# Hybrid attention and pooling block followed by a routed expert layer

A Trainium2 kernel in Tile, and a series of changes to it. Each change is traced through the code, then its result is given.

The front half streams weight chunks on the sync queue into units of `wpool`; ScalarE and VectorE split each piece into a high and a low float32r part, and TensorE accumulates their products in banks of `psA`. Norms, attention heads and pooling windows are placed between those steps through `along`, using banks of `psB`. The output projection then gives the residual rows, which `turn_h` transposes and `logits` multiplies by `wr` into the bank `lgp[0]`; the logits decide which of 32 experts serves each token. Each expert gathers at most `C` = 32 rows by one-hot matmuls and reads its weights from a ring of eight units in three pools (experts 0 and 1 in part from single tiles); all but the last add their results into `y`, while a conditional `overflow` block serves tokens beyond 32 per expert. The framework places semaphore waits from the tiles that each instruction reads and writes, and a tile of a tag waits for a slot that an earlier tile has released.

## The inputs

The reference program's inputs, by name, type and shape:

~~~text
x: float32 [1, 256, 2048]
norm1_g: float32 [1, 2048]
w_in: float32 [1, 2048, 4096]
lambda_q1: float32 [1, 64]
lambda_k1: float32 [1, 64]
lambda_q2: float32 [1, 64]
lambda_k2: float32 [1, 64]
subln_g: float32 [1, 128]
pool_w: float32 [1, 4, 256, 256]
pool_scale: float32 [1, 1024]
w_out: float32 [1, 2048, 2048]
norm2_g: float32 [1, 2048]
w_coarse: float32 [1, 2048, 4]
b_coarse: float32 [1, 4]
w_fine: float32 [1, 4, 2048, 8]
b_fine: float32 [1, 4, 8]
w_gate: float32 [1, 32, 2048, 512]
w_up: float32 [1, 32, 2048, 512]
w_down: float32 [1, 32, 512, 2048]
final_norm_g: float32 [2048]
~~~

## The kernel

This version passes the check below. Parts that the changes do not touch are left out, as marked.

~~~python
import math
from contextlib import ExitStack
import concourse.bass as bass
import concourse.tile as tile
from concourse import mybir
from concourse.masks import make_identity
from concourse._compat import with_exitstack
F32 = mybir.dt.float32
F32R = mybir.dt.float32r
BF16 = mybir.dt.bfloat16
I32 = mybir.dt.int32
AF = mybir.ActivationFunctionType
OP = mybir.AluOpType
AX = mybir.AxisListType
P = 128
T = 2
S = 256
D = 2048
KT = D // P
NCK = 512
NH = 8
HD = 64
VD = 128
NG = 4
EG = 8
NE = NG * EG
FF = 512
NR = NG + NE
C = 32
EB = P // C
EPS = 1e-6
GU_ORDER = ([(h, m) for h in range(2) for m in range(2)], [(h, m) for m in range(2) for h in range(2)])
WINDOWS = (2, 4, 8, 16)
LAM_INIT = 0.8 - 0.6 * math.exp(-0.3 * 0)
N1, N2, N3 = 4, 3, 1
UN = 4096
AHEAD = 3
@with_exitstack
def hybrid_block(ctx: ExitStack, tc: tile.TileContext, x, xT, par, lam4d, rbias, w_in, pool_w, w_out, w_out_b,
                 w_gate, w_up, w_down, out):
    nc = tc.nc
    SB = lambda name, side, bufs=1: tc.tile_pool(name=name, bufs=bufs, side=side, reuse_waits="tile")
    const = ctx.enter_context(SB("const", "left"))
    wpool = ctx.enter_context(SB("wpool", "left"))
    mpool = ctx.enter_context(SB("mpool", "left"))
    left = ctx.enter_context(ExitStack())
    right = ctx.enter_context(ExitStack())
    psum = ctx.enter_context(ExitStack())
    def PS(name):
        return psum.enter_context(tc.tile_pool(name=name, bufs=4, space=bass.MemoryType.PSUM, reuse_waits="tile"))
    stage = left.enter_context(SB("stage", "left"))
    front = right.enter_context(SB("front", "right"))
    psA, psB = PS("psA"), PS("psB")
    def bank(name):
        return psB.tile([P, 512], F32, tag="b", name=name)
    def wunit(name):
        return wpool.tile([P, UN], F32, tag="w", name=name, bufs=N1)
    pv = const.tile([P, 4 * KT + KT * NR + 9], F32, name="par")
    nc.scalar.dma_start(pv[:, 0:KT], par[:, 0:KT])
    g1, g2, g2c, gfc = (pv[:, i * KT:(i + 1) * KT] for i in range(4))
    wr = pv[:, 4 * KT:4 * KT + KT * NR].rearrange("p (k c) -> p k c", k=KT)
    psc = pv[:, 4 * KT + KT * NR:4 * KT + KT * NR + 8]
    sg = pv[:, 4 * KT + KT * NR + 8:4 * KT + KT * NR + 9]
    xv = x[0].rearrange("(t p) d -> t p d", p=P)
    views = [w_in[c] for c in (4, 5, 0, 2, 1, 3, 6, 7)] + [w_out[c] for c in range(3)] + [w_out_b[c] for c in range(2)]
    orders = [range(4)] * 8 + [(0, 2, 1, 3)] * 3 + [range(2)] * 2
    def load_chunk(c):
        n = 16 // len(orders[c])
        out, parts_ = [], UN // (n * views[c].shape[2])
        for h in range(0, len(orders[c]), parts_):
            js = orders[c][h:h + parts_]
            u = wunit(f"w{c}_{h}").rearrange("p (k n) -> p k n", k=n * parts_)
            if js[-1] - js[0] == len(js) - 1:
                nc.sync.dma_start(u, views[c][:, n * js[0]:n * js[0] + n * parts_, :])
            for i, j in enumerate(js):
                if js[-1] - js[0] != len(js) - 1:
                    nc.sync.dma_start(u[:, n * i:n * i + n, :], views[c][:, n * j:n * j + n, :])
                out.append(u[:, n * i:n * i + n, :])
        return out
    xraw, chunks = [], {}
    u = None
    for j in range(4):
        xr = front.tile([P, 4, S], F32, tag="t4", name=f"xraw{j}", bufs=4)
        xraw.append(xr)
        if j % 2 == 0:
            u = wunit(f"w0_{j // 2}").rearrange("p (k n) -> p k n", k=8)
            chunks.setdefault(0, []).extend([u[:, 0:4, :], u[:, 4:8, :]])
        v, k0 = views[0][:, 8 * (j // 2):8 * (j // 2) + 8, :], 4 * (j % 2)
        for i in (0, 2):
            nc.sync.dma_start(xr[:, i:i + 2, :], xT[:, 4 * j + i:4 * j + i + 2, :])
            n = 2 if j else 1
            for k in range(i, i + 2, n):
                nc.sync.dma_start(u[:, k0 + k:k0 + k + n, :], v[:, k0 + k:k0 + k + n, :])
    chunks[1] = load_chunk(1)
    xt = wunit("xt").rearrange("p (t d) -> p t d", t=T)
# ... lines 96 to 99 left out
    lam4 = front.tile([P, 4, HD], F32, name="lam4")
    nc.sync.dma_start(lam4, lam4d[None].to_broadcast([P, 4, HD]))
    rb = const.tile([P, NR], F32, name="rb")
    nc.sync.dma_start(rb, rbias.to_broadcast([P, NR]))
    ones_b = const.tile([P, P], BF16, name="ones_b")
    nc.vector.memset(ones_b, 1.0)
    zero_b = front.tile([P, NCK], BF16, tag="k1", name="zero_b")
    nc.vector.memset(zero_b, 0.0)
    def keep_warm(rhs, n, name, stands=None):
        pw_ = bank(name)
        for _ in range(n):
            nc.tensor.matmul(pw_[:, 0:rhs.shape[-1]], ones_b if stands is None else stands, rhs, start=True, stop=True)
    keep_warm(zero_b, 10, "warm0")
    nc.scalar.activation(const.tile([P, 1], F32, tag="root", name="exp0", bufs=2), ones_b[:, 0:1], AF.Exp)
    ident = const.tile([P, P], F32, name="ident")
    make_identity(nc, ident)
    ip = front.tile([P, 3 * P], I32, name="ip")
    negd = front.tile([P, 3 * P], F32, name="negd")
# ... lines 118 to 123 left out
    ones = const.tile([P, P], F32, name="ones")
    nc.vector.memset(ones, 1.0)
    tri_b = const.tile([P, P], BF16, name="tri_b")
    nc.vector.tensor_scalar(tri_b, ip[:, 0:P], 0.0, None, op0=OP.is_ge)
    iota_s = const.tile([P, EB, C], F32, name="iota_s")
    nc.gpsimd.iota(iota_s, pattern=[[0, EB], [1, C]], base=1, channel_multiplier=0,
                   allow_small_or_imprecise_dtypes=True)
    low = const.tile([P, EG, EG], F32, name="low")
# ... lines 132 to 134 left out
    iota_m = const.tile([P, NG], F32, name="iota_m")
    nc.gpsimd.iota(iota_m, pattern=[[1, NG]], base=-NG, channel_multiplier=0,
                   allow_small_or_imprecise_dtypes=True)
    sel = const.tile([P, C], F32, name="sel")
# ... lines 139 to 141 left out
    def rsqrt(pool, dst, ssq, n, tag):
        shp = list(ssq.shape)
        a = pool.tile(shp, F32, tag=tag + "a", name=tag + "a")
        nc.vector.tensor_scalar(a, ssq, 1.0 / n, EPS, op0=OP.mult, op1=OP.add)
        h = pool.tile(shp, I32, tag=tag + "h", name=tag + "h")
        nc.vector.tensor_scalar(h, a.bitcast(I32), 1, None, op0=OP.logical_shift_right)
        nc.vector.tensor_scalar(dst.bitcast(I32), h, -1.0, float(0x5F3759DF), op0=OP.mult, op1=OP.add)
        q = pool.tile(shp, F32, tag=tag + "q", name=tag + "q")
        for _ in range(3):
            nc.vector.tensor_mul(q, dst, dst)
            nc.vector.scalar_tensor_tensor(q, q, -0.5, a, op0=OP.mult, op1=OP.mult)
            nc.vector.scalar_tensor_tensor(dst, q, 1.5, dst, op0=OP.add, op1=OP.mult)
    def rsqrt_of(dst, a, tag):
        q = const.tile(list(a.shape), F32, tag=tag + "q", name=tag + "q", bufs=2)
        root = nc.scalar.activation(q, a, AF.Sqrt)
        nc.vector.reciprocal(dst, q)
        nc.vector.tensor_mul(q, dst, dst)
        nc.vector.scalar_tensor_tensor(q, q, -0.5, a, op0=OP.mult, op1=OP.mult)
        nc.vector.scalar_tensor_tensor(dst, q, 1.5, dst, op0=OP.add, op1=OP.mult)
        return root
    def load_root(after):
        nc.scalar.activation(const.tile([P, 1], F32, tag="root", name="root", bufs=2), after, AF.Sqrt, scale=0.0)
    xhi = [front.tile([P, 8, S], F32R, name=f"xhi{i}") for i in range(2)]
    xlo = [front.tile([P, 8, S], F32R, name=f"xlo{i}") for i in range(2)]
    def split_x(k):
        hi, xk = xhi[k // 8][:, k % 8, :], xraw[k // 4][:, k % 4, :]
        nc.scalar.activation(hi, xk, AF.Copy, scale=g1[:, k:k + 1])
        nc.vector.scalar_tensor_tensor(xlo[k // 8][:, k % 8, :], xk, g1[:, k:k + 1], hi.bitcast(F32),
                                       op0=OP.mult, op1=OP.subtract)
    mhi = [mpool.tile([P, 8, S], F32R, tag="m", name=f"mhi{i}", bufs=4) for i in range(2)]
    mlo = [mpool.tile([P, 8, S], F32R, tag="m", name=f"mlo{i}", bufs=4) for i in range(2)]
# ... lines 173 to 176 left out
    def split(s_):
        c, jj, i = steps[s_]
        if c not in chunks:
            chunks[c] = load_chunk(c)
        u = chunks[c][jj]
        k = u.shape[1] // 4
        hi, lo = (stage.tile([P, NCK], F32R, tag=n, name=f"{n}{s_}", bufs=AHEAD + 1)
                  .rearrange("p (k n) -> p k n", k=k) for n in ("whi", "wlo"))
        w = u[:, i * k:i * k + k, :]
        nc.scalar.copy(hi, w)
        nc.vector.tensor_sub(lo, w, hi.bitcast(F32))
        parts[s_] = hi, lo
    def multiply(s_):
        c, jj, i = steps[s_]
        whi, wlo = parts.pop(s_)
        ks, n = whi.shape[1:]
        first, last = s_ == start[c], s_ == start[c + 1] - 1
        if first:
            accs[c] = [psA.tile([P, NCK], F32, tag="acc", name=f"acc{c}_{t}")[:, 0:n] for t in range(2)]
        for kk in range(ks):
            k = (4 * orders[c][jj] + i) * ks + kk
            st, sp = first and kk == 0, last and kk == ks - 1
            ahi, alo = ((v[k // 8][:, k % 8, :] for v in (xhi, xlo)) if c < 8 else
                        (v[k // 8][:, k % 8, :] for v in (mhi, mlo)))
            if c < 2 or c >= 8:
                for t in range(T):
                    tp = slice(t * P, (t + 1) * P)
                    nc.tensor.matmul(accs[c][t], ahi[:, tp], whi[:, kk, :], start=st, stop=False)
                    nc.tensor.matmul(accs[c][t], ahi[:, tp], wlo[:, kk, :], start=False, stop=False)
                    nc.tensor.matmul(accs[c][t], alo[:, tp], whi[:, kk, :], start=False, stop=sp)
            else:
                for ct in range(4):
                    o = accs[c][ct // 2][:, ct % 2 * S:ct % 2 * S + S]
                    wh, wl = whi[:, kk, ct * P:(ct + 1) * P], wlo[:, kk, ct * P:(ct + 1) * P]
                    for l, r, b, e in ((wh, ahi, st and ct % 2 == 0, False), (wh, alo, False, False),
                                       (wl, ahi, False, sp)):
                        nc.tensor.matmul(o, l, r, start=b, stop=e, skip_group_check=True)
    along = [[] for _ in range(len(steps) + 1)]
    def at(step):
        def add(f):
            along[step].append(f)
            return f
        return add
    ssq1 = const.tile([P, T], F32, tag="ss", name="ssq1")
    ssq1p = const.tile([P, T, 4], F32, tag="ssq", name="ssq1p")
    rstd1 = const.tile([P, T], F32, tag="rstd", name="rstd1")
    rrow = front.tile([P, S], F32, name="rrow")
    rrow2 = rrow[:, None, :].to_broadcast([P, 2, S])
    nlam = const.tile([P, 1], F32, name="nlam")
    inv = front.tile([P, 16], F32, name="inv")
    def x_squares(t):
        for n in range(4):
            cs = slice(n * NCK, (n + 1) * NCK)
            nc.scalar.activation(xt[t][:, cs], xt[t][:, cs], AF.Square, accum_out=ssq1p[:, t, n:n + 1])
# ... lines 231 to 233 left out
    def _():
        nc.vector.tensor_reduce(ssq1, ssq1p, axis=AX.X, op=OP.add)
        rsqrt(const, rstd1, ssq1, D, "n")
        dg = front.tile([P, T, P], F32, tag="k1", name="dg")
        for t in range(T):
            nc.vector.tensor_scalar(dg[:, t, :], ident, rstd1[:, t:t + 1], None, op0=OP.mult)
        evac_v(0)
        @at(32)
        def _():
            prr = bank("prr")
            nc.tensor.matmul(prr[:, 0:S], ones, dg.rearrange("p t s -> p (t s)"), start=True, stop=True)
            nc.vector.tensor_copy(rrow, prr[:, 0:S])
    vt = front.tile([P, T, 8 * VD], F32, name="vt")
    def evac_v(c):
        for t in range(T):
            nc.vector.tensor_scalar(vt[:, t, c * NCK:(c + 1) * NCK], accs[c][t], rstd1[:, t:t + 1], None,
                                    op0=OP.mult)
    at(32)(lambda: evac_v(1))
    @at(36)
    def _():
        lj, ls = lam4[:, 0::2, :], const.tile([P, 2], F32, name="ls")
        nc.vector.tensor_mul(lj, lj, lam4[:, 1::2, :])
        nc.vector.tensor_reduce(ls, lj, axis=AX.X, op=OP.add)
        nc.scalar.activation(ls, ls, AF.Exp)
        nc.vector.tensor_sub(nlam, ls[:, 1:2], ls[:, 0:1])
        nc.vector.tensor_scalar(nlam, nlam, LAM_INIT, None, op0=OP.subtract)
        nc.vector.tensor_scalar(sg, sg, 1.0 - LAM_INIT, None, op0=OP.mult)
        nc.vector.tensor_tensor(wr, wr, g2c[:, :, None].to_broadcast([P, KT, NR]), op=OP.mult)
        nc.gpsimd.iota(inv, pattern=[[1, 16]], base=1, channel_multiplier=0, allow_small_or_imprecise_dtypes=True)
        nc.vector.reciprocal(inv, inv)
    rng = (slice(0, P), slice(P, 3 * P))
    qk, heads, sums = {}, {}, {}
    def evac_qk(c, i):
        d = qk[c, i] = front.tile([P, 4, S], F32, tag="t4", name=f"{'qk'[i]}{c}", bufs=4)
        for j in range(2):
            a = accs[2 + 2 * c + i][j].rearrange("p (c s) -> p c s", c=2)
            if i == 0:
                nc.vector.scalar_tensor_tensor(d[:, 2 * j:2 * j + 2, :], a, HD ** -0.5, rrow2,
                                               op0=OP.mult, op1=OP.mult)
            else:
                nc.vector.tensor_tensor(d[:, 2 * j:2 * j + 2, :], a, rrow2, op=OP.mult)
    def scores(h):
        c = h // 4
        if h % 4 == 0:
            heads[c] = front.tile([P, 4, T, VD], F32, tag="t4", name=f"o{c}", bufs=4)
            sums[c] = front.tile([P, 4, T], F32, tag="ss", name=f"ss{c}", bufs=2)
        q, k = (qk[c, i][:, h % 4, :] for i in range(2))
        s = front.tile([P, 2, 3 * P], F32, tag="s", name=f"s{h}", bufs=2)
# ... lines 282 to 289 left out
        nm = front.tile([P, 2, 2], F32, tag="nm", name=f"nm{h}", bufs=2)
        sm = front.tile([P, 2, 2], F32, tag="sm", name=f"sm{h}", bufs=2)
# ... lines 292 to 304 left out
    def turn(h):
        s = qk.pop(("s", h))
        pa = bank(f"pa{h}")
        for i in range(3):
            nc.tensor.transpose(pa[:, i * P:(i + 1) * P], s[:, 0, i * P:(i + 1) * P], ident)
        aT = qk["a", h] = front.tile([P, 3 * P], F32, tag="aT", name=f"aT{h}", bufs=2)
        nc.scalar.copy(aT, pa[:, 0:3 * P])
    def values(h):
        aT, o, ss = qk.pop(("a", h)), heads[h // 4][:, h % 4], sums[h // 4][:, h % 4, :]
        po = bank(f"po{h}").rearrange("p (t n) -> p t n", t=4)
        hc = slice(h * VD, (h + 1) * VD)
        nc.tensor.matmul(po[:, 0, :], aT[:, 0:P], vt[:, 0, hc], start=True, stop=True)
        nc.tensor.matmul(po[:, 1, :], aT[:, P:2 * P], vt[:, 0, hc], start=True, stop=False)
        nc.tensor.matmul(po[:, 1, :], aT[:, 2 * P:3 * P], vt[:, 1, hc], start=False, stop=True)
        nc.vector.tensor_copy(o, po[:, 0:T, :])
        sq = front.tile([P, VD], F32, tag="sq", name=f"sq{h}", bufs=2)
        for t in range(T):
            nc.scalar.activation(sq, o[:, t, :], AF.Square, accum_out=ss[:, t:t + 1])
    def put_mixed(k, ps, scale):
        hi = mhi[k // 8][:, k % 8, :]
        nc.scalar.activation(hi, ps, AF.Copy, scale=scale)
        nc.vector.scalar_tensor_tensor(mlo[k // 8][:, k % 8, :], ps, scale, hi.bitcast(F32),
                                       op0=OP.mult, op1=OP.subtract)
    def sub_norm(c):
        rs = front.tile([P, 4, T], F32, tag="rs", name=f"rs{c}", bufs=2)
        rsqrt(front, rs, sums[c], VD, "sub")
        nc.vector.tensor_tensor(heads[c], heads[c], rs[:, :, :, None].to_broadcast([P, 4, T, VD]), op=OP.mult)
    def heads_out(c):
        for i in range(4):
            pm = bank(f"pm{c}{i}")
            for t in range(T):
                nc.tensor.transpose(pm[:, t * P:(t + 1) * P], heads[c][:, i, t, :], ident)
            put_mixed(4 * c + i, pm[:, 0:S], sg)
# ... lines 338 to 349 left out
    def windows(gi):
        w, acc = WINDOWS[gi], accs[6 + gi // 2][gi % 2]
        ug = front.tile([P, 2, 16 + S], F32, tag="ug", name=f"ug{gi}", bufs=2)
        nc.vector.memset(ug[:, :, 0:16], 0.0)
        nc.vector.tensor_tensor(ug[:, :, 16:], acc.rearrange("p (c s) -> p c s", c=2), rrow2, op=OP.mult)
        cur, n = ug, 1
        while n < w:
            lo = 16 - (w - 2 * n)
            nxt = front.tile([P, 2, 16 + S], F32, tag="win", name=f"win{gi}_{n}", bufs=2)
            nc.vector.tensor_add(nxt[:, :, lo:], cur[:, :, lo:], cur[:, :, lo - n:16 + S - n])
            cur, n = nxt, 2 * n
        pd = pools[gi] = front.tile([P, 2, S], F32, tag="pd", name=f"pd{gi}", bufs=2)
        nc.vector.scalar_tensor_tensor(pd[:, :, w:], cur[:, :, 16 + w:], 1.0 / w, ug[:, :, 16 + w:],
                                       op0=OP.mult, op1=OP.subtract)
        nc.vector.tensor_mul(pd[:, :, 0:w], cur[:, :, 16:16 + w], inv[:, None, 0:w].to_broadcast([P, 2, w]))
        nc.vector.tensor_sub(pd[:, :, 0:w], pd[:, :, 0:w], ug[:, :, 16:16 + w])
    def pool_out(gi):
        pd = pools.pop(gi)
        pp = bank(f"pp{gi}").rearrange("p (e s) -> p e s", e=2)
        for et in range(2):
            for ct in range(2):
                nc.tensor.matmul(pp[:, et, :], pw[:, gi, ct, et * P:(et + 1) * P], pd[:, ct, :],
                                 start=(ct == 0), stop=(ct == 1))
        for et in range(2):
            put_mixed(NH + 2 * gi + et, pp[:, et, :], psc[:, 2 * gi + et:2 * gi + et + 1])
    @at(start[6])
    def _():
        nonlocal pw
        pw = wunit("pw")[:, 0:2048].rearrange("p (g c e) -> p g c e", g=4, c=2)
        nc.sync.dma_start(pw, pool_w)
    pw = None
    for gi in range(4):
        at(start[7 + gi // 2] + 2 * (gi % 2))(lambda gi=gi: windows(gi))
        at(start[7 + gi // 2] + 6 + 2 * (gi % 2))(lambda gi=gi: pool_out(gi))
    ht, lgp, xb = [], [], {}
    back = None
    cols = [(n * NCK, NCK) for n in range(3)] + [(3 * NCK + n * NCK // 2, NCK // 2) for n in range(2)]
    ssq2 = const.tile([P, T, 5], F32, name="ssq2")
    def load_x(n):
        c0, cn = cols[n]
        for t in range(T):
            xb[n, t] = back.tile([P, NCK], F32, tag="eo" + "hl"[t], name=f"xb{n}{t}", bufs=1)[:, 0:cn]
            nc.gpsimd.dma_start(xb[n, t], xv[t][:, c0:c0 + cn])
    def by_rows(t, n):
        c0, cn = cols[n]
        return ht[t].rearrange("s k p -> s p k")[:, c0 // KT:(c0 + cn) // KT, :]
    def keep_h(n):
        for t in range(T):
            nc.scalar.copy(by_rows(t, n), xb[n, t].rearrange("s (p k) -> s p k", k=KT))
    def residual(n):
        if n == 0:
            lgp.append(bank("lgp"))
        for t in range(T):
            h, acc = xb[n, t], accs[8 + n][t]
            nc.vector.tensor_add(h, h, acc)
            if t and n == 4:
                nc.vector.scalar_tensor_tensor(acc, h, 1.0, h, op0=OP.mult, op1=OP.mult,
                                               accum_out=ssq2[:, t, n:n + 1])
            else:
                nc.scalar.activation(acc, h, AF.Square, accum_out=ssq2[:, t, n:n + 1])
    ss2 = const.tile([P, T], F32, name="ss2")
    @at(start[12] + 4)
    def _():
        nc.vector.tensor_reduce(ss2, ssq2[:, :, 0:4], axis=AX.X, op=OP.add)
        nc.vector.tensor_scalar(ss2, ss2, 1.0 / D, EPS, op0=OP.mult, op1=OP.add)
        load_root(ss2[:, 0:1])
    hTs = {}
    def turn_h(n):
        half = cols[n][1] // P // 2
        for i in range(2):
            pt = bank(f"hTp{n}{i}").rearrange("p (k t s) -> p k t s", k=2, t=T)[:, 0:half]
            for t in range(T):
                for kk in range(half):
                    c0 = (half * i + kk) * P
                    nc.tensor.transpose(pt[:, kk, t, :], xb[n, t][:, c0:c0 + P], ident)
            hT = hTs[n, i] = back.tile([P, 2, T, P], F32, tag=f"part{i}", name=f"hT{n}{i}", bufs=1)[:, 0:half]
            (nc.scalar.copy if i else nc.vector.tensor_copy)(hT, pt)
    def logits(n):
        c0, cn = cols[n]
        half = cn // P // 2
        for i in range(2):
            hT = hTs.pop((n, i))
            for kk in range(half):
                k = c0 // P + half * i + kk
                nc.tensor.matmul(lgp[0][0:NR, 0:S], wr[:, k, :], hT[:, kk].rearrange("p t s -> p (t s)"),
                                 start=(k == 0), stop=(k == KT - 1))
    for n in range(4):
        at(start[9 + n])(lambda n=n: residual(n))
        at(start[9 + n] + 2)(lambda n=n: turn_h(n))
        at(start[9 + n] + 3)(lambda n=n: keep_h(n))
        at(start[9 + n] + 4)(lambda n=n: (logits(n), load_x(n + 1)))
    for s_ in range(AHEAD):
        split_x(s_)
        split(s_)
    for s_ in range(len(steps)):
        if s_ + AHEAD < KT:
            split_x(s_ + AHEAD)
        if s_ + AHEAD < len(steps):
            split(s_ + AHEAD)
        if s_ == start[8] + 12:
            right.close()
            back = right.enter_context(SB("back", "right"))
            for t in range(T):
                ht.append(back.tile([P, KT, P], F32, name=f"h{t}"))
            load_x(0)
        for f in along[s_]:
            f()
        multiply(s_)
    residual(4)
    turn_h(4)
    logits(4)
    nc.vector.scalar_tensor_tensor(ss2, ssq2[:, :, 4], 1.0 / D, ss2, op0=OP.mult, op1=OP.add)
    rstd2 = const.tile([P, T], F32, name="rstd2")
    root2 = rsqrt_of(rstd2, ss2, "n2")
    hot = back.tile([P, NCK // 2], BF16, tag="hot", name="hot", bufs=1)
    nc.scalar.copy(hot, xb[4, 0])
    keep_warm(hot, 8, "warm1")
    lgT = back.tile([P, T, P], F32, tag="bk", name="lgT", bufs=2)[0:NR]
    pl = bank("pl").rearrange("p (t c) -> p t c", t=T)
    turned = nc.scalar.copy(lgT.rearrange("p t s -> p (t s)"), lgp[0][0:NR, 0:S])
    for t in range(T):
        plt = nc.tensor.transpose(pl[:, t, 0:NR], lgT[:, t, :], ident[0:NR, 0:NR])
    with tc.issue_after(plt.ins):
        keep_warm(hot, 34, "warm11")
    lg = const.tile([P, T, NR], F32, name="lg")
    for t in range(T):
        nc.vector.scalar_tensor_tensor(lg[:, t, :], pl[:, t, 0:NR], rstd2[:, t:t + 1], rb,
                                       op0=OP.mult, op1=OP.add)
    with tc.issue_after(turned.ins):
        keep_h(4)
    left.close()
    psum.close()
    stage2 = left.enter_context(SB("stage2", "left"))
    psA, psB = PS("psA2"), PS("psB2")
    def small(name, *shape):
        return const.tile([P, *shape], F32, name=name)
# ... lines 486 to 507 left out
    msk = const.tile([P, T, NG, EG], BF16, name="msk")
# ... lines 509 to 512 left out
    pos = bank("pos")
    nc.tensor.matmul(pos[:, 0:NE], tri_b, mskf[:, 0, :], start=True, stop=True)
    nc.tensor.matmul(pos[:, NE:2 * NE], ones_b, mskf[:, 0, :], start=True, stop=False)
    nc.tensor.matmul(pos[:, NE:2 * NE], tri_b, mskf[:, 1, :], start=False, stop=True)
    slot = small("slot", T, NE)
    nc.vector.tensor_tensor(slot, pos[:, 0:2 * NE].rearrange("p (t e) -> p t e", t=T), mskf, op=OP.mult)
    gate_v = w_gate[0].rearrange("e (p k) f -> e p k f", k=KT)
    up_v = w_up[0].rearrange("e (p k) f -> e p k f", k=KT)
    down_v = w_down[0].rearrange("e (p k) n -> e p k n", k=4)
    ring = ["b"] * N2 + ["w"] * N1 + ["s"] * N3
    nth = [0]
    def unit(name):
        r = ring[nth[0] % len(ring)]
        nth[0] += 1
        pool, bufs = {"b": (back, N2), "w": (wpool, N1), "s": (stage2, N3)}[r]
        return pool.tile([P, UN], F32, tag=r, name=name, bufs=bufs)
    def single(name, own):
        return back.tile([P, D], F32, tag="b1", name=name, bufs=1) if own else \
            mpool.tile([P, D], F32, tag="m", name=name, bufs=4)
    def load_expert(e):
        gu, ds = ([], []), []
        for h, m in GU_ORDER[e == NE - 1]:
            if (e, h, m) == (0, 0, 0):
                for k in range(0, 8, 4):
                    gu[0].append(single(f"wg0_{k}", k == 0).rearrange("p (k f) -> p k f", k=4))
                    nc.sync.dma_start(gu[0][-1], gate_v[0, :, k:k + 4, :])
                continue
            u = unit(f"w{'gu'[m]}{e}_{h}").rearrange("p (k f) -> p k f", k=8)
            src = (gate_v, up_v)[m][e, :, 8 * h:8 * h + 8, :]
            n = 4 if e == NE - 1 else 8
            for k in range(0, 8, n):
                nc.sync.dma_start(u[:, k:k + n, :], src[:, k:k + n, :])
            gu[m].extend([u[:, 0:4, :], u[:, 4:8, :]])
        if e < 2:
            for f in range(2):
                ds.append(single(f"wd{e}_{f}", e and f == 0))
                nc.sync.dma_start(ds[-1], down_v[e, :, f, :])
        if e < NE - 1:
            for h in range(e < 2, 2):
                u = unit(f"wd{e}_{h}").rearrange("p (f n) -> p f n", f=2)
                nc.sync.dma_start(u, down_v[e, :, 2 * h:2 * h + 2, :])
                ds.extend([u[:, 0, :], u[:, 1, :]])
        else:
            for h in range(2):
                u = unit(f"wd{e}_{h}").rearrange("p (f n) -> p f n", f=2)
                for f in range(2):
                    ds.append(u[:, f, :])
                    nc.sync.dma_start(ds[-1], down_v[e, :, 2 * h + f, :])
        return gu, ds
    def gather(b):
        oh = back.tile([P, T, EB, C], F32, tag="oh", name=f"oh{b}", bufs=2)
        last_oh = nc.vector.tensor_tensor(
            oh, slot[:, :, b * EB:(b + 1) * EB, None].to_broadcast([P, T, EB, C]),
            iota_s[:, None].to_broadcast([P, T, EB, C]), op=OP.is_equal)
        xe = mpool.tile([P, KT, P], F32, tag="m", name=f"xe{b}", bufs=4)
        def step(k4):
            pg_ = bank(f"pg{b}_{k4}")
            for kk in range(4):
                for t in range(T):
                    nc.tensor.matmul(pg_[:, kk * P:(kk + 1) * P], ht[t][:, 4 * k4 + kk, :],
                                     oh[:, t].rearrange("p e s -> p (e s)"), start=(t == 0), stop=(t == T - 1))
            nc.vector.tensor_tensor(xe[:, 4 * k4:4 * k4 + 4, :], pg_.rearrange("p (k s) -> p k s", k=4),
                                    g2[:, 4 * k4:4 * k4 + 4, None].to_broadcast([P, 4, P]), op=OP.mult)
        return xe, step, last_oh
    def expert_in(e, xe, gu, rs, step=None):
        i = e % EB
        acc = [psA.tile([P, 512], F32, tag="acc", name=f"gu{e}{m}") for m in range(2)]
        for h, m in GU_ORDER[e == NE - 1]:
            for j in (2 * h, 2 * h + 1):
                if step and m == 0:
                    step(j)
                for kk in range(4):
                    nc.tensor.matmul(acc[m][C * kk:C * (kk + 1), :], xe[:, 4 * j + kk, i * C:(i + 1) * C],
                                     gu[m][j][:, kk, :], start=(j == 0), stop=(j == 3))
        hT = bank(f"hT{e}").rearrange("p (m f s) -> p m f s", m=4, f=4)
        for m in range(2):
            part = back.tile([P, FF], F32, tag=f"part{m}", name=f"part{m}_{e}", bufs=1)
            o, a = part.rearrange("s (k p) -> s k p", k=4), acc[m].rearrange("s (p k) -> s k p", k=4)
            if e == NE - 1 and m:
                keep_warm(gu[m][3][:, 3, 0:P], 3, "warm21", ones)
            if m == 0 or e == NE - 1:
                nc.scalar.activation(o, a, AF.Copy, scale=rs)
            else:
                nc.vector.tensor_scalar(o, a, rs, None, op0=OP.mult)
            for f in range(4):
                nc.tensor.matmul(hT[:, m, f, :], part[:, f * P:(f + 1) * P], sel, start=True, stop=True)
        if e == NE - 1:
            keep_warm(part[:, 0:P], 3, "warm22", ones)
        hs = back.tile([P, 4, C], F32, tag="hs", name=f"hs{e}", bufs=2)
        nc.scalar.activation(hs, hT[:, 0], AF.Silu)
        nc.vector.tensor_mul(hs, hs, hT[:, 1])
        return hs
    def way_back(e):
        pb = bank(f"pb{e}")
        last = e == NE - 1
        rep = back.tile([P, T, P], F32, tag="rep", name=f"rep{e}", bufs=1)
        for t in range(T):
            nc.vector.tensor_scalar(rep[:, t], iota_s.rearrange("p a s -> p (a s)"), slot[:, t, e:e + 1],
                                    None, op0=OP.is_equal)
            if not last:
                nc.tensor.transpose(pb[:, t * P:(t + 1) * P], rep[:, t], ident)
        for t in range(T):
            nc.tensor.matmul(pb[:, S:S + 2], rep[:, t], cwr[:, t, e:NE + 1:NE - e], start=(t == 0), stop=(t == T - 1))
        ws_ = back.tile([P, 2], F32, tag="ws", name=f"ws{e}", bufs=2)
        if last:
            for t in range(T):
                nc.tensor.matmul(pb[:, S + 2:S + 3], rep[:, t], tok4[:, t:t + 1], start=(t == 0), stop=(t == T - 1))
            nc.vector.tensor_copy(ws_, pb[:, S:S + 2])
            nc.vector.tensor_copy(place, pb[:, S + 2:S + 3])
            return rep, ws_[:, 0:1], ws_[:, 1:2]
        bk = back.tile([P, T, P], F32R, tag="bk", name=f"bk{e}", bufs=2)
        nc.vector.tensor_copy(bk, pb[:, 0:S].rearrange("p (t s) -> p t s", t=T))
        nc.vector.tensor_copy(ws_, pb[:, S:S + 2])
        return bk, ws_[:, 0:1], ws_[:, 1:2]
    def products(e, hs, ds):
        pd = bank(f"pd{e}")
        for f in range(4):
            for n in range(4):
                nc.tensor.matmul(pd[C * n:C * (n + 1), :], hs[:, f, :], ds[f][:, n * NCK:(n + 1) * NCK],
                                 start=(f == 0), stop=(f == 3))
            if e == NE - 1 and f < 3:
                keep_warm(ds[f][:, 0:P], 4, f"warm3{f}", ones)
        return pd
    def expert_out(e, hs, ds, bk, ws_):
        pd = products(e, hs, ds)
        eo = hi, lo = [back.tile([P, NCK], F32R, tag="eo" + v, name=f"eo{v}{e}", bufs=1) for v in "hl"]
        nc.scalar.activation(hi, pd, AF.Copy, scale=ws_)
        nc.vector.scalar_tensor_tensor(lo, pd, ws_, hi.bitcast(F32), op0=OP.mult, op1=OP.subtract)
        for t in range(T):
            for n in range(4):
                ps = bank(f"py{e}_{t}{n}")
                rows = slice(C * n, C * (n + 1))
                for i in range(2):
                    nc.tensor.matmul(ps, bk[rows, t, :], eo[i][rows, :], start=(i == 0), stop=(i == 1))
                cs = slice(n * NCK, (n + 1) * NCK)
                if e:
                    nc.vector.tensor_add(y[t][:, cs], y[t][:, cs], ps)
                else:
                    v = [a.rearrange("s (p k) -> s p k", k=KT) for a in (y[t][:, cs], ps)]
                    nc.vector.tensor_add(v[0], ht[t].rearrange("s k p -> s p k")[:, 32 * n:32 * n + 32, :], v[1])
    def overflow(hnT, wts):
        kcnt = const.tile([P, 1], F32, name="kcnt")
        cwo = const.tile([P, T, NE], F32, name="cwo")
        iota_e = const.tile([P, NE], F32, name="iota_e")
        pick = const.tile([P, NE], F32, name="pick")
        ccol = const.tile([P, 1], F32, name="ccol")
        nc.gpsimd.iota(iota_e, pattern=[[1, NE]], base=0, channel_multiplier=0,
                       allow_small_or_imprecise_dtypes=True)
        nc.vector.tensor_scalar(cwo, slot, float(C), None, op0=OP.is_gt)
        nc.vector.tensor_mul(cwo, cwo, cwf)
        for t in range(T):
            dgr = back.tile([P, T, P], F32, tag="rep", name=f"dgr{t}", bufs=1)[:, 0]
            nc.vector.tensor_scalar(dgr, ident, rstd2[:, t:t + 1], None, op0=OP.mult)
            for k4 in range(4):
                pt = bank(f"hnp{t}{k4}")
                for kk in range(4):
                    nc.tensor.matmul(pt[:, kk * P:(kk + 1) * P], ht[t][:, 4 * k4 + kk, :], dgr,
                                     start=True, stop=True)
                nc.vector.tensor_tensor(hnT[:, 4 * k4:4 * k4 + 4, :], pt.rearrange("p (k s) -> p k s", k=4),
                                        g2[:, 4 * k4:4 * k4 + 4, None].to_broadcast([P, 4, P]), op=OP.mult)
            nc.vector.memset(kcnt, 0.0)
            with tc.For_i(0, NE, 1) as e:
                acc = [psA.tile([P, 512], F32, tag="acc", name=f"og{t}{m}") for m in range(2)]
                for m, v in enumerate((gate_v, up_v)):
                    for k in range(KT):
                        wt = wts[:, 2 * m + k % 2, :]
                        nc.gpsimd.dma_start(wt, v[bass.ds(e, 1), :, k, :].rearrange("o p f -> (o p) f"))
                        for f in range(4):
                            nc.tensor.matmul(acc[m][:, f * P:(f + 1) * P], wt[:, f::4], hnT[:, k, :],
                                             start=(k == 0 and f == 0), stop=(k == KT - 1), skip_group_check=True)
                hs = back.tile([P, FF], F32, tag="eoh", name=f"ohs{t}", bufs=1)
                nc.scalar.activation(hs, acc[0], AF.Silu)
                nc.vector.tensor_mul(hs, hs, acc[1])
                nc.vector.tensor_scalar(pick, iota_e, kcnt, None, op0=OP.is_equal)
                nc.vector.tensor_mul(pick, pick, cwo[:, t, :])
                nc.vector.tensor_reduce(ccol, pick, axis=AX.X, op=OP.add)
                nc.vector.tensor_scalar(kcnt, kcnt, 1.0, None, op0=OP.add)
                for n in range(4):
                    cs = slice(n * NCK, (n + 1) * NCK)
                    po = bank(f"opo{t}{n}")
                    for f in range(4):
                        wt = wts[:, f, :]
                        nc.gpsimd.dma_start(wt, down_v[bass.ds(e, 1), :, f, cs].rearrange("o p f -> (o p) f"))
                        nc.tensor.matmul(po, hs[:, f * P:(f + 1) * P], wt, start=(f == 0), stop=(f == 3))
                    nc.vector.scalar_tensor_tensor(y[t][:, cs], po, ccol, y[t][:, cs], op0=OP.mult, op1=OP.add)
    ws = {0: load_expert(0)}
    xe, step, routed = gather(0)
    keep_warm(hot, 18, "warm2")
    y = [mpool.tile([P, D], F32, tag="m", name=f"y{t}", bufs=4) for t in range(T)]
    def weigh():
# ... lines 703 to 722 left out
        most_i = const.tile([P, 1], I32, name="most_i")
        nc.vector.tensor_reduce(most, pcn[:, 0:NE], axis=AX.X, op=OP.max)
        nc.vector.tensor_copy(most_i, most)
        return cw, most_i
    with tc.issue_after(routed.ins):
        cwr, most_i = weigh()
        cwf = cwr[:, :, 0:NE]
        bk0 = way_back(0)
    hs0 = expert_in(0, xe, ws[0][0], bk0[2], step)
    ws[1] = load_expert(1)
    tok4 = const.tile([P, T], F32, name="tok4")
    nc.gpsimd.iota(tok4, pattern=[[4 * P, T]], base=4, channel_multiplier=4, allow_small_or_imprecise_dtypes=True)
    place = const.tile([P, 1], F32, name="place")
    quarter = const.tile([P, 1], F32, name="quarter")
    for n in range(4):
        nc.vector.memset(quarter[C * n:C * (n + 1), :], n - 4.0)
    def all_rows(gf, junk):
        ssq3 = const.tile([P, T, 4], F32, tag="ssq", name="ssq3")
        ss3 = const.tile([P, T], F32, tag="ss", name="ss3")
        rstd3 = const.tile([P, T], F32, tag="rstd", name="rstd3")
        for t in range(T):
            for n in range(4):
                ys, acc = y[t][:, n * NCK:(n + 1) * NCK], ssq3[:, t, n:n + 1]
                if t and n < 2:
                    nc.vector.scalar_tensor_tensor(junk[0], ys, 1.0, ys, op0=OP.mult, op1=OP.mult, accum_out=acc)
                else:
                    nc.scalar.activation(junk[1], ys, AF.Square, accum_out=acc)
        nc.vector.tensor_reduce(ss3, ssq3, axis=AX.X, op=OP.add)
        rsqrt(const, rstd3, ss3, D, "n")
        for t in range(T):
            for n in range(4):
                cs = slice(n * NCK, (n + 1) * NCK)
                nc.vector.scalar_tensor_tensor(y[t][:, cs], y[t][:, cs], rstd3[:, t:t + 1], gf[:, cs],
                                               op0=OP.mult, op1=OP.mult)
            nc.sync.dma_start(out[0].rearrange("(t p) d -> t p d", p=P)[t], y[t])
    for e in range(NE):
        if 1 < e + 1 < NE:
            ws[e + 1] = ws.get(e + 1) or load_expert(e + 1)
        if e and e % EB == 0:
            xe, step, _ = gather(e // EB)
            for j in range(4):
                step(j)
        gu, ds = ws.pop(e)
        if e == NE - 1:
            break
        bk, ws_, rs = way_back(e) if e else bk0
        hs = expert_in(e, xe, gu, rs) if e else hs0
        expert_out(e, hs, ds, bk, ws_)
        if e == NE // 2 - 2:
            n_most = nc.values_load(most_i[0:1, 0:1], min_val=0, max_val=S)
            hnT = mpool.tile([P, KT, P], F32, tag="m", name="hnT", bufs=4)
            wts = back.tile([P, 4, FF], F32, tag="b1", name="wts", bufs=1)
            with tc.If(n_most > C):
                overflow(hnT, wts)
        if e == NE - 4:
            gf = mpool.tile([P, D], F32, tag="m", name="gf", bufs=4)
            for n in range(4):
                dgf = back.tile([P, 4, P], F32, tag="part1", name=f"dgf{n}", bufs=1)
                for kk in range(4):
                    nc.vector.tensor_scalar(dgf[:, kk, :], ident, gfc[:, 4 * n + kk:4 * n + kk + 1], None, op0=OP.mult)
                pgf = bank(f"pgf{n}")
                nc.tensor.matmul(pgf, ones, dgf.rearrange("p k s -> p (k s)"), start=True, stop=True)
                nc.scalar.copy(gf[:, n * NCK:(n + 1) * NCK], pgf)
    rows, ws_, rs = way_back(e)
    own = back.tile([P, 4, NCK], F32, tag="b1", name="own", bufs=1)
    yr, gr, z, sq = (own[:, i, :] for i in range(4))
    pr = bank("pr")
    for t in range(T):
        for n in range(4):
            nc.tensor.matmul(pr[C * n:C * (n + 1), :], rows[:, t, C * n:C * (n + 1)], y[t][:, n * NCK:(n + 1) * NCK],
                             start=(t == 0), stop=(t == T - 1))
    nc.scalar.copy(yr, pr)
    for n in range(4):
        nc.scalar.copy(gr[C * n:C * (n + 1), :], gf[C * n:C * (n + 1), n * NCK:(n + 1) * NCK])
    same = back.tile([P, EB, C], F32, tag="oh", name="same", bufs=2)
    for n in range(4):
        nc.vector.tensor_copy(same[:, n, :], sel)
    index = const.tile([P, 1], mybir.dt.uint32, name="index")
    empty = const.tile([P, 1], F32, name="empty")
    nc.vector.tensor_scalar(empty, place, 0.0, 4.0 * D, op0=OP.is_equal, op1=OP.mult)
    nc.vector.tensor_add(place, place, quarter)
    nc.vector.tensor_add(index, place, empty)
    all_rows(gf, (z, sq))
    hs = expert_in(e, xe, gu, rs)
    load_root(hs[:, 0, 0:1])
    pd = products(e, hs, ds)
    ssr = const.tile([P, 2], F32, name="ssr")
    for i in range(2):
        cs = slice(i * NCK // 2, (i + 1) * NCK // 2)
        nc.vector.scalar_tensor_tensor(z[:, cs], pd[:, cs], ws_, yr[:, cs], op0=OP.mult, op1=OP.add)
        nc.scalar.activation(sq[:, cs], z[:, cs], AF.Square, accum_out=ssr[:, i:i + 1])
    pn = bank("pn")
    for i in range(2):
        nc.tensor.matmul(pn[:, 0:1], same.rearrange("p a s -> p (a s)"), ssr[:, i:i + 1], start=(i == 0), stop=(i == 1))
    ms = const.tile([P, 1], F32, name="ms")
    rr = const.tile([P, 1], F32, name="rr")
# ... lines 819 to 824 left out
_OUTS = [((1, 256, 2048), 'float32')]
# ... lines 826 to 848 left out
def kernel(**inputs):
# ... lines 850 to 856 left out
    for name, a in _layout(inputs).items():
        a = _np.ascontiguousarray(a)
        arrays[f"in_{name}_dram"] = a
        args.append(nc.dram_tensor(f"in_{name}_dram", a.shape, _mybir.dt.from_np(a.dtype), kind="ExternalInput").ap())
    for i, (shape, dtype) in enumerate(_OUTS):
        dt = _mybir.dt.from_np(_np.dtype(dtype))
        args.append(nc.dram_tensor(f"out_{i}_dram", shape, dt, kind="ExternalOutput").ap())
# ... lines 864 to 869 left out
~~~

## The check

Each version is built for the chip and then run in the instruction-level simulator with its race detector on. The run must end, and the outputs must be finite and agree with the reference within bounds. A version can fail by a data race (a PSUM bank conflict among them), a semaphore race, a deadlock, NaN or inf, wrong values, a read of memory that it has not written, or a refusal by the build. The simulator fills memory that was never written with NaN and refuses most reads of bytes that still belong to an earlier tile. Tile gives a tile its slot at its first write; tiles of one tag take their slots in the order in which the code first writes them, while other ready work may be reordered; a deadlock over slots is found when the kernel is built.

## Change 1, to the kernel above

~~~diff
--- before.py
+++ after.py
@@ -427,12 +427,12 @@
     def logits(n):
         c0, cn = cols[n]
         half = cn // P // 2
-        for i in range(2):
-            hT = hTs.pop((n, i))
-            for kk in range(half):
-                k = c0 // P + half * i + kk
-                nc.tensor.matmul(lgp[0][0:NR, 0:S], wr[:, k, :], hT[:, kk].rearrange("p t s -> p (t s)"),
-                                 start=(k == 0), stop=(k == KT - 1))
+        hT = [hTs.pop((n, i)) for i in range(2)]
+        for kk in range(half):
+            for i in range(2):
+                nc.tensor.matmul(lgp[0][64 * i:64 * i + NR, 0:S], wr[:, c0 // P + half * i + kk, :],
+                                 hT[i][:, kk].rearrange("p t s -> p (t s)"),
+                                 start=(n == 0 and kk == 0), stop=(n == 4))
     for n in range(4):
         at(start[9 + n])(lambda n=n: residual(n))
         at(start[9 + n] + 2)(lambda n=n: turn_h(n))
@@ -464,11 +464,16 @@
     hot = back.tile([P, NCK // 2], BF16, tag="hot", name="hot", bufs=1)
     nc.scalar.copy(hot, xb[4, 0])
     keep_warm(hot, 8, "warm1")
-    lgT = back.tile([P, T, P], F32, tag="bk", name="lgT", bufs=2)[0:NR]
+    lgT = back.tile([P, T, P], F32, tag="bk", name="lgT", bufs=2)
     pl = bank("pl").rearrange("p (t c) -> p t c", t=T)
-    turned = nc.scalar.copy(lgT.rearrange("p t s -> p (t s)"), lgp[0][0:NR, 0:S])
+    for i in range(2):
+        rows = slice(64 * i, 64 * i + NR)
+        turned = (nc.vector.tensor_copy, nc.scalar.copy)[i](
+            lgT[rows].rearrange("p t s -> p (t s)"), lgp[0][rows, 0:S])
     for t in range(T):
-        plt = nc.tensor.transpose(pl[:, t, 0:NR], lgT[:, t, :], ident[0:NR, 0:NR])
+        for i in range(2):
+            rows = slice(64 * i, 64 * i + NR)
+            plt = nc.tensor.matmul(pl[:, t, 0:NR], lgT[rows, t, :], ident[rows, rows], start=(i == 0), stop=(i == 1))
     with tc.issue_after(plt.ins):
         keep_warm(hot, 34, "warm11")
     lg = const.tile([P, T, NR], F32, name="lg")
~~~

The change has `logits` accumulate the two halves of each column block in the partitions from 0 and from 64 of `lgp[0]`, and adds them through accumulating matmuls on `lgT[rows]` into `pl`. Two things are to be checked: whether the matmuls from row groups 0 and 64 write the one bank of `pl` in a permitted way, and whether each `start` flag in `logits` clears only its own half's quadrants.

In the final sum `lgT[rows, t, :]` is the stationary operand. Its 36 rows start at partition 0 for `i` = 0 and at partition 64 for `i` = 1, so the two matmuls sit in different row tiles of the array. Both write `pl[:, t, 0:NR]`: one bank, all four quadrants, 36 fp32 columns. The first needs the VectorE copy of rows 0 to 35, the second the ScalarE copy of rows 64 to 99, and neither copy waits for the first matmul. Only their places in the PE queue separate the two. The Trainium skill's page "PSUM — Partial Sum Buffer" states that software must order such row-tile writes to one bank and quadrant, and that four or more columns raise a collision error.

In `logits`, the outputs cover partitions 0 to 35, which are quadrants 0 and 1, and partitions 64 to 99, which are quadrants 2 and 3. A `start` clears written bits only in the quadrants its output touches, so the halves stay intact. The pair of writes to `pl` is a race.

Verdict: it fails with a data race.

Result: the version failed with a data race.

~~~text
PsumBankConflict: PSUM bank conflict (core 0): PE WRITE(pl_3554) and the earlier PE WRITE(pl_3554) both use PSUM bank 7, partitions 0-31, and nothing orders them: the earlier instruction is PE instruction #2022 and engine PE is only synchronized with PE instructions through #2013. PSUM collision: two Tensor Engine matmuls from different row tiles (stationary operands at SBUF partitions 0 and 64, tiling mode 64x128) write the same PSUM bank quadrant (partitions 0-127 and 0-127) without ordering. The PE array runs different row tiles of one tiling mode concurrently; on trn2 this is NRT error 1004 (PSUM_COLLISION) at 4 or more fp32 columns per matmul and silently wrong sums at 1-2 columns. Order the two with a semaphore wait, or put them on different banks. (neuron-cc's scheduler fences such pairs, in a pass concourse does not run; Tile serializes the accesses to each PSUM bank.)
[cut]
~~~

## Change 2, to the kernel above

~~~diff
--- before.py
+++ after.py
@@ -427,12 +427,12 @@
     def logits(n):
         c0, cn = cols[n]
         half = cn // P // 2
-        for i in range(2):
-            hT = hTs.pop((n, i))
-            for kk in range(half):
-                k = c0 // P + half * i + kk
-                nc.tensor.matmul(lgp[0][0:NR, 0:S], wr[:, k, :], hT[:, kk].rearrange("p t s -> p (t s)"),
-                                 start=(k == 0), stop=(k == KT - 1))
+        hT = [hTs.pop((n, i)) for i in range(2)]
+        for kk in range(half):
+            for i in range(2):
+                nc.tensor.matmul(lgp[0][64 * i:64 * i + NR, 0:S], wr[:, c0 // P + half * i + kk, :],
+                                 hT[i][:, kk].rearrange("p t s -> p (t s)"),
+                                 start=(n == 0 and kk == 0), stop=(n == 4))
     for n in range(4):
         at(start[9 + n])(lambda n=n: residual(n))
         at(start[9 + n] + 2)(lambda n=n: turn_h(n))
@@ -452,6 +452,10 @@
             for t in range(T):
                 ht.append(back.tile([P, KT, P], F32, name=f"h{t}"))
             load_x(0)
+            lgT = back.tile([P, T, P], F32, tag="bk", name="lgT", bufs=2)
+            nc.vector.memset(lgT, 0.0)
+            pick = back.tile([P, EB * C], F32, tag="hs", name="pick", bufs=2)[:, 0:NR]
+            nc.vector.tensor_add(pick, ident[:, 0:NR], ident[:, 64:64 + NR])
         for f in along[s_]:
             f()
         multiply(s_)
@@ -464,11 +468,13 @@
     hot = back.tile([P, NCK // 2], BF16, tag="hot", name="hot", bufs=1)
     nc.scalar.copy(hot, xb[4, 0])
     keep_warm(hot, 8, "warm1")
-    lgT = back.tile([P, T, P], F32, tag="bk", name="lgT", bufs=2)[0:NR]
     pl = bank("pl").rearrange("p (t c) -> p t c", t=T)
-    turned = nc.scalar.copy(lgT.rearrange("p t s -> p (t s)"), lgp[0][0:NR, 0:S])
+    for i in range(2):
+        rows = slice(64 * i, 64 * i + NR)
+        turned = (nc.vector.tensor_copy, nc.scalar.copy)[i](
+            lgT[rows].rearrange("p t s -> p (t s)"), lgp[0][rows, 0:S])
     for t in range(T):
-        plt = nc.tensor.transpose(pl[:, t, 0:NR], lgT[:, t, :], ident[0:NR, 0:NR])
+        plt = nc.tensor.matmul(pl[:, t, 0:NR], lgT[:, t, :], pick, start=True, stop=True)
     with tc.issue_after(plt.ins):
         keep_warm(hot, 34, "warm11")
     lg = const.tile([P, T, NR], F32, name="lg")
~~~

The change accumulates router logits in two partition groups of `lgp[0]`, copies both into an `lgT` zeroed earlier, and sums them with one full-height matmul against `pick`. Two things are to be checked: whether every row of `lgT` that the copies do not write holds zero when the matmul reads it, and whether the two groups' `start` flags leave each other's sums in `lgp[0]` intact.

`nc.vector.memset(lgT, 0.0)` writes all 128 partitions at step `start[8] + 12`. The two copies later write the same tile, so they are ordered behind it, and they replace rows 0 to 35 and 64 to 99. Rows 36 to 63 and 100 to 127 keep zero until the matmuls read them. `lgT` holds one of the two `bk` slots meanwhile; the next tile of that tag, from `way_back(0)`, has the other. `pick` has ones at (c, c) and (64 + c, c), so one matmul over all 128 rows gives row c plus row 64 + c, with no second row tile involved.

In `logits`, `half` is 2, 2, 2, 1, 1, so each `i` issues eight matmuls and the pair covers all 16 chunks. `start` is true once per `i`. The outputs occupy partitions 0 to 35 and 64 to 99. The Trainium skill's page "PSUM — Partial Sum Buffer" says that a start clears bits only in the bank's quadrants that the output touches: 0 and 1, or 2 and 3. Neither group disturbs the other, and `pl` receives the full logits.

Verdict: it passes the check.

Result: the version passed the check.

## Change 3, on top of change 2

~~~diff
--- before.py
+++ after.py
@@ -468,13 +468,16 @@
     hot = back.tile([P, NCK // 2], BF16, tag="hot", name="hot", bufs=1)
     nc.scalar.copy(hot, xb[4, 0])
     keep_warm(hot, 8, "warm1")
+    lgT = back.tile([P, T, P], F32, tag="bk", name="lgT", bufs=2)
     pl = bank("pl").rearrange("p (t c) -> p t c", t=T)
     for i in range(2):
         rows = slice(64 * i, 64 * i + NR)
         turned = (nc.vector.tensor_copy, nc.scalar.copy)[i](
             lgT[rows].rearrange("p t s -> p (t s)"), lgp[0][rows, 0:S])
     for t in range(T):
-        plt = nc.tensor.matmul(pl[:, t, 0:NR], lgT[:, t, :], pick, start=True, stop=True)
+        for i in range(2):
+            rows = slice(64 * i, 64 * i + NR)
+            plt = nc.tensor.matmul(pl[:, t, 0:NR], lgT[rows, t, :], ident[rows, rows], start=(i == 0), stop=(i == 1))
     with tc.issue_after(plt.ins):
         keep_warm(hot, 34, "warm11")
     lg = const.tile([P, T, NR], F32, name="lg")
~~~

The change allocates a fresh `lgT` before the copies and replaces the matmul against `pick` with two accumulating matmuls per `t`, on partitions from 0 and from 64. Two things are to be checked: whether the matmuls read only rows of the new `lgT` that the copies wrote, and whether the two row groups may accumulate into the same bank of `pl` as they are issued.

The copies write rows 0 to 35 and 64 to 99 of the new `lgT`, and the matmuls take `lgT[rows, t, :]` with the same two row ranges. `ident[rows, rows]` is a 36 by 36 identity block in each case. Every row that is read has been written, and the earlier memset tile and `pick` simply lose their readers. `bk` has two slots, so the new tile fits.

For each `t` the two matmuls write `pl[:, t, 0:NR]`, which is 128 partitions by 36 fp32 columns of one bank. The stationary rows begin at partition 0 and at partition 64, hence two row tiles. One matmul depends on the VectorE copy and the other on the ScalarE copy, and neither copy depends on the first matmul. The second is merely next in the PE queue. The Trainium skill's page "TensorE: Matmul & The Clock Gate" states that matmuls in distinct row groups run concurrently, starting about 4 ns apart. `start=(i == 0)` settles what the second should add to, but orders nothing. Both write the same bank and quadrants at once, which is a race on `pl`.

Verdict: it fails with a data race.

Result: the version failed with a data race.

~~~text
PsumBankConflict: PSUM bank conflict (core 0): PE WRITE(pl_3558) and the earlier PE WRITE(pl_3558) both use PSUM bank 7, partitions 0-31, and nothing orders them: the earlier instruction is PE instruction #2022 and engine PE is only synchronized with PE instructions through #2013. PSUM collision: two Tensor Engine matmuls from different row tiles (stationary operands at SBUF partitions 0 and 64, tiling mode 64x128) write the same PSUM bank quadrant (partitions 0-127 and 0-127) without ordering. The PE array runs different row tiles of one tiling mode concurrently; on trn2 this is NRT error 1004 (PSUM_COLLISION) at 4 or more fp32 columns per matmul and silently wrong sums at 1-2 columns. Order the two with a semaphore wait, or put them on different banks. (neuron-cc's scheduler fences such pairs, in a pass concourse does not run; Tile serializes the accesses to each PSUM bank.)
[cut]
~~~

## Change 4, on top of change 2

~~~diff
--- before.py
+++ after.py
@@ -427,12 +427,12 @@
     def logits(n):
         c0, cn = cols[n]
         half = cn // P // 2
-        hT = [hTs.pop((n, i)) for i in range(2)]
-        for kk in range(half):
-            for i in range(2):
-                nc.tensor.matmul(lgp[0][64 * i:64 * i + NR, 0:S], wr[:, c0 // P + half * i + kk, :],
-                                 hT[i][:, kk].rearrange("p t s -> p (t s)"),
-                                 start=(n == 0 and kk == 0), stop=(n == 4))
+        for i in range(2):
+            hT = hTs.pop((n, i))
+            for kk in range(half):
+                k = c0 // P + half * i + kk
+                nc.tensor.matmul(lgp[0][0:NR, 0:S], wr[:, k, :], hT[:, kk].rearrange("p t s -> p (t s)"),
+                                 start=(k == 0), stop=(k == KT - 1))
     for n in range(4):
         at(start[9 + n])(lambda n=n: residual(n))
         at(start[9 + n] + 2)(lambda n=n: turn_h(n))
~~~

The change has `logits` accumulate all `KT` products in `lgp[0][0:NR]` again, while the two copies into `lgT` and the matmul against `pick` stay. Two things are to be checked: whether `lgp[0]` rows 64 to 64 + `NR` hold defined values when the second copy reads them, and whether the sum that `pick` forms in `pl` equals the full logits.

The matmul in `logits` now has the output `lgp[0][0:NR, 0:S]`, partitions 0 to 35, for both values of `i`. The copy loop still runs twice: for `i` = 0 VectorE reads `lgp[0]` rows 0 to 35, and for `i` = 1 ScalarE reads rows 64 to 99. A matmul over 36 output partitions touches quadrants 0 and 1 only, so quadrants 2 and 3 of the bank receive nothing for this tile. `psB` has four slots for tag `b`, and tiles such as the four `pp` banks of `pool_out` and the two `hTp` banks of `turn_h(0)` come before the first write of `lgp`. The bytes under rows 64 to 99 belong to an earlier tile, and the second copy reads them.

`pick` has ones at (c, c) and (64 + c, c), so `pl` would receive the full logit in row c plus whatever lies in row 64 + c. A chip would therefore add old bank contents to every logit. The refused read comes first, at the ScalarE copy, before that sum is formed.

Verdict: it reads memory that it has not written, or goes out of bounds.

Result: the version read memory that it had not written, or went out of bounds.

~~~text
RuntimeError: Attempt to read data for psum tensor lgp_2833 (id: 65) accessed memory that's potentially conflicting with
  - pp2_2695 (line 55, id: 63)
~~~

## Change 5, on top of change 2

~~~diff
--- before.py
+++ after.py
@@ -468,13 +468,11 @@
     hot = back.tile([P, NCK // 2], BF16, tag="hot", name="hot", bufs=1)
     nc.scalar.copy(hot, xb[4, 0])
     keep_warm(hot, 8, "warm1")
+    lgT = back.tile([P, T, P], F32, tag="bk", name="lgT", bufs=2)[0:NR]
     pl = bank("pl").rearrange("p (t c) -> p t c", t=T)
-    for i in range(2):
-        rows = slice(64 * i, 64 * i + NR)
-        turned = (nc.vector.tensor_copy, nc.scalar.copy)[i](
-            lgT[rows].rearrange("p t s -> p (t s)"), lgp[0][rows, 0:S])
+    turned = nc.scalar.copy(lgT.rearrange("p t s -> p (t s)"), lgp[0][0:NR, 0:S])
     for t in range(T):
-        plt = nc.tensor.matmul(pl[:, t, 0:NR], lgT[:, t, :], pick, start=True, stop=True)
+        plt = nc.tensor.transpose(pl[:, t, 0:NR], lgT[:, t, :], ident[0:NR, 0:NR])
     with tc.issue_after(plt.ins):
         keep_warm(hot, 34, "warm11")
     lg = const.tile([P, T, NR], F32, name="lg")
~~~

The change allocates an `lgT` of `NR` rows before the copy, fills it from `lgp[0][0:NR]` alone, and transposes it into `pl` with `ident`. Two things are to be checked: whether rows 0 to `NR` of `lgp[0]` hold the logits summed over all `KT` chunks, and whether tag `bk` has a free slot for the new `lgT` beside the memset one.

`logits` in the version it starts from writes `lgp[0][64 * i:64 * i + NR, 0:S]` with chunk `c0 // P + half * i + kk`. `half` is 2 for the first three blocks and 1 for the last two. With `i` = 0 the chunks are 0, 1, 4, 5, 8, 9, 12 and 14; with `i` = 1 they are 2, 3, 6, 7, 10, 11, 13 and 15. Rows 0 to 35 therefore hold eight of the `KT` = 16 products, and rows 64 to 99 hold the other eight. `turned` copies `lgp[0][0:NR, 0:S]` alone, and the transpose with `ident[0:NR, 0:NR]` only turns those rows. `lg` is then scaled and biased from half sums, for every token and all 36 columns.

The new `lgT` is one `bk` tile of two; the earlier one is memset and has no reader left, so a slot is there. The copy writes rows 0 to 35 and the transpose reads just these, so each access is defined. The missing eight chunks change the router logits by far more than rounding, and the outputs leave the bounds.

Verdict: it gives wrong values.

Result: the version gave wrong values.

~~~text
output 0 (1, 256, 2048): relative error 1.029e+00 (under 2e-2 is asked for); farthest at (0, 1, 1401): -30.002737045288086 for 18.85845184326172
~~~
